# A change to a kernel

A Trainium2 kernel in Tile. Each change is traced through the code before it is run; then its result is given, and at the end why.

## The inputs

From the reference program:

~~~python
D_MODEL = 1024
BATCH = 1
SEQ = 512
DEPTH = 2
GRID_W = 64
NA_HEADS = 8
NA_HEAD_DIM = 64
NA_WIN_ROWS = 8
NA_WIN_COLS = 16
NA_W = NA_HEADS * NA_HEAD_DIM
RET_HEADS = 4
RET_QK_DIM = 128
RET_V_DIM = 256
RET_CHUNK = 128
RET_QK_W = RET_HEADS * RET_QK_DIM
RET_V_W = RET_HEADS * RET_V_DIM
ROPE_BASE = 10000.0
IN_SIZES = (NA_W, NA_W, NA_W, RET_QK_W, RET_QK_W, RET_V_W, RET_V_W, D_MODEL, D_MODEL)
IN_SPLITS = tuple(int(s) for s in np.cumsum(IN_SIZES)[:-1])
D_IN = int(sum(IN_SIZES))
D_FF = 2816
CONV_W = 3
PLE_DIM = 256
LN_EPS = 1e-5
GN_EPS = 1e-6
DEEPNORM_ALPHA = (2.0 * DEPTH) ** 0.25
DEEPNORM_BETA = (8.0 * DEPTH) ** -0.25
kernel_name = "hybrid_na2d_retention_deepnorm_encoder"
_drawn_inputs = setup_inputs
def setup_inputs(seed: int = 0) -> dict:
    key = jax.random.key(seed)
    ks = jax.random.split(key, 20)
    f32 = jnp.float32
    nrm = lambda k, shape: jax.random.normal(k, shape, f32)
    beta = DEEPNORM_BETA
    col_scale = np.ones((D_IN,), np.float32)
    col_scale[2 * NA_W:3 * NA_W] = beta
    v0 = 3 * NA_W + 2 * RET_QK_W
    col_scale[v0:v0 + RET_V_W] = beta
    gam = 1.0 - 2.0 ** (-5.0 - np.arange(RET_HEADS))
    base_logit = jnp.asarray(np.log(gam / (1.0 - gam)), f32)
    return {
        "x": nrm(ks[0], (BATCH, SEQ, D_MODEL)),
        "p": nrm(ks[1], (DEPTH, BATCH, SEQ, PLE_DIM)),
        "w_in": nrm(ks[2], (DEPTH, D_MODEL, D_IN)) * (D_MODEL ** -0.5) * jnp.asarray(col_scale),
        "na_rpb": 0.02 * nrm(ks[3], (DEPTH, NA_HEADS, 2 * NA_WIN_ROWS - 1, 2 * NA_WIN_COLS - 1)),
        "ret_decay_f": base_logit + 0.01 * nrm(ks[4], (DEPTH, RET_HEADS)),
        "ret_decay_b": base_logit + 0.01 * nrm(ks[5], (DEPTH, RET_HEADS)),
        "w_branch_a": nrm(ks[6], (DEPTH, NA_W, D_MODEL)) * (NA_W ** -0.5) * beta,
        "w_branch_b": nrm(ks[7], (DEPTH, RET_V_W, D_MODEL)) * (RET_V_W ** -0.5) * beta,
        "w_out": nrm(ks[8], (DEPTH, D_MODEL, D_MODEL)) * (D_MODEL ** -0.5) * beta,
        "ln1_g": 1.0 + 0.02 * nrm(ks[9], (DEPTH, D_MODEL)),
        "ln1_b": 0.02 * nrm(ks[10], (DEPTH, D_MODEL)),
        "w_up": nrm(ks[11], (DEPTH, D_MODEL, 2 * D_FF)) * (D_MODEL ** -0.5) * beta,
        "conv_w": nrm(ks[12], (DEPTH, CONV_W, 2 * D_FF)) * (CONV_W ** -0.5),
        "conv_b": 0.02 * nrm(ks[13], (DEPTH, 2 * D_FF)),
        "w_down": nrm(ks[14], (DEPTH, D_FF, D_MODEL)) * (D_FF ** -0.5) * beta,
        "w_ple_gate": nrm(ks[15], (DEPTH, D_MODEL, D_MODEL)) * (D_MODEL ** -0.5),
        "w_ple_proj": nrm(ks[16], (DEPTH, PLE_DIM, D_MODEL)) * (PLE_DIM ** -0.5) * beta,
        "ln2_g": 1.0 + 0.02 * nrm(ks[17], (DEPTH, D_MODEL)),
        "ln2_b": 0.02 * nrm(ks[18], (DEPTH, D_MODEL)),
    }
def setup_inputs(seed=0):
    import zlib
    import numpy as np
    out = dict(_drawn_inputs(seed))
    spreads = {}
    factors = {'na_rpb': 54.139,
     'ret_decay_f': 22.664,
     'ret_decay_b': 22.888,
     'w_branch_a': 5.787,
     'conv_b': 8.0}
    for name, (base, spread) in spreads.items():
        noise = np.random.default_rng([zlib.crc32(name.encode()), seed]).standard_normal(out[name].shape)
        drawn = base * np.exp(spread * noise) if base else spread * noise
        out[name] = __import__('jax').numpy.asarray(drawn.astype(out[name].dtype))
    for name, factor in factors.items():
        out[name] = (out[name] * factor).astype(out[name].dtype)
    return out
~~~

## The kernel

This version passes the check below. Parts that the changes do not touch are left out, as marked.

~~~python
import math
import numpy as np
import concourse.bass as bass
import concourse.tile as tile
from concourse import mybir
F32 = mybir.dt.float32
F32R = mybir.dt.float32r
AF = mybir.ActivationFunctionType
ALU = mybir.AluOpType
AX = mybir.AxisListType
P = 128
D = 1024
T = 512
DEPTH = 2
NCH = 148
DFF = 2816
NF = DFF // P
LN_EPS = 1e-5
GN_EPS = 1e-6
ALPHA = (2.0 * DEPTH) ** 0.25
RPB_PAD = 16
RPB_N = 8 * 15 * 31
N_UNIT = 27
N_RAW = 3
N_W = 3
N_TMP = 6
N_WARM = 9
UP0, DN0 = 82, 126
SEGS = (3, 4, 4)
LOOK = 3
HELD = {3: ("a", "c"), 4: ("c",)}
XT_HELD = (("t3",), ("t3", "t4"))
DEEP = 5
FILL = ("q1", "k1", "ga4", "nq0", "nk0", "q2", "ga5", "k2", "ga6", "nq1", "nk1", "q3", "ga7", "k3", "nq2", "nk2",
        "nq3", "nk3", "vn")
RET_AT = (1, 5, 9, 15)
NA_AT = (17, 19, 21, 23, 25, 27, 30, 32)
ORD = ('vector', 'scalar', 'tensor', 'gpsimd', 'sync')
RESIDENT = {(l, c) for l in range(DEPTH) for c in range(68, 72)}
VG0 = ("p0", "p1", "0a", "0c", "1a", "1c", "ga0", "0t1", "ga1", "0t2", "ga2", "0d", "0t3", "1t1", "0t4", "ga3", "1t2", "q0", "1d", "1t3", "k0", "1t4")
VG1 = ("0a", "0c", "1a", "1c", "ga0", "0t1", "ga1", "0t2", "ga2", "0d", "0t3", "1t1", "0t4", "ga3", "1t2", "q0", "1d", "1t3", "k0", "1t4")
VG = (VG0, VG1)
BOUND = ("t4a", "t4b", "p0", "tr", "p1")
VG_DEEP = 3
VG_EARLY = "d"
VG_HELD = (("0t1", "1t1", "0t2", "1t3", "0c"), ("0a", "0c", "0t1", "1t1", "1t3"))
def _ap(t, off, dims):
    return bass.AP(t.tensor, t.offset + off, [list(t.ap[0])] + [list(d) for d in dims])
class _Ordered:
    on = set()
    def __init__(self, tc, eng, name):
        self.tc, self.eng, self.name = tc, eng, name
    def __getattr__(self, op):
        f = getattr(self.eng, op)
        if self.name not in _Ordered.on:
            return f
        def g(*a, **k):
            r = f(*a, **k)
            self.tc.keep_in_program_order(r)
            return r
        return g
class _Engines:
    def __init__(self, tc):
        for n in ("vector", "scalar", "tensor", "gpsimd", "sync"):
            setattr(self, n, _Ordered(tc, getattr(tc.nc, n), n))
def _f(a):
    return a.bitcast(F32)
def trunk(tc, wpack, x_nat, x_tr, p_tr, rpb, decay, ln_par, ln_col, conv, cos_t, sin_t, dist, xi_d, zd, mask, ident_d, out):
    nc = _Engines(tc)
    _Ordered.on = set()
    from contextlib import ExitStack
    with ExitStack() as es:
        pool = lambda name, bufs, **k: es.enter_context(tc.tile_pool(name=name, bufs=bufs, **k))
# ... lines 74 to 81 left out
        pp = pool("psum", 8, space=bass.MemoryType.PSUM)
        dp = pool("scr", 1, space=bass.MemoryType.DRAM)
        cnt = [0]
        def nm(s):
            cnt[0] += 1
            return f"{s}_{cnt[0]}"
        def unit_r(s):
            return up.tile([P, 2, 512], F32R, tag="u", name=nm(s))
        def unit_f(s, shape=(P, 1024)):
            return up.tile(list(shape), F32, tag="u", name=nm(s))
        def tmp(s, n=512):
            return tp.tile([P, n], F32, tag="t", name=nm(s))
        def bank(s):
            return pp.tile([P, 512], F32, tag="b", name=nm(s))
        def small(s, n):
            return sp.tile([P, n], F32, tag=f"s{n}", name=nm(s))
        ident = cp.tile([P, P], F32, name="ident")
        dist_sb = cp.tile([P, 384], F32, name="dist_sb")
        xi_sb = cp.tile([P, 512], F32, name="xi_sb")
        zd_sb = cp.tile([P, 4], F32, name="zd_sb")
        mask_sb = cp.tile([P, 512], F32, name="mask_sb")
        cos_sb = cp.tile([P, 512], F32, name="cos_sb")
        sin_sb = cp.tile([P, 512], F32, name="sin_sb")
        mhalf = cp.tile([P, 8], F32, name="mhalf")
        nc.gpsimd.memset(mhalf, -0.5)
        def split(hi, lo, src):
            nc.scalar.copy(hi, src)
            nc.vector.tensor_sub(lo, src, _f(hi))
        class Item:
            def __init__(self, kind, src, width, pool=None, plus=None, own=None):
                self.kind, self.src, self.width, self.pool, self.plus, self.own = kind, src, width, pool, plus, own
                self.raw = self.hl = None
                self.nxt = self.early = self.block = None
# ... lines 115 to 145 left out
        def vg_items(l):
            by = {}
            for b in range(2):
                pos = {(q, j): (l, 12 * b + 2 * i + j, 0, 1024) for i, q in enumerate("acbd") for j in range(2)}
                for it in block_items(pos, {k[1:]: up for k in VG_HELD[l] if k[0] == str(b)}, VG_EARLY):
                    it.block = b
                    by.setdefault(f"{b}{it.kind}", []).append(it)
            return [it for k in VG[l] for it in (by[k] if k in by else plain_items(l, k))]
# ... lines 154 to 166 left out
        class Stream:
# ... lines 168 to 191 left out
            def add(self, it):
                l, c, o, w = it.plus
                nc.gpsimd.dma_start(it.raw[:, :w], wpack[l, c][:, o:o + w], accum_op=ALU.add)
            def flush(self, block):
                for it in self.late.pop(block):
                    self.add(it)
            def fetch(self, it, part=None):
                l, c, o, w = it.src
                if it.raw is None:
                    if it.own:
                        it.raw = up.tile([P, 1024], F32, tag="u", name=nm("raw" + it.kind))
                    else:
                        it.raw = rp.tile([P, 1024], F32, tag="raw", name=nm("raw"))
                cs = slice(0, w) if part is None else slice(part * 512, (part + 1) * 512)
                nc.sync.dma_start(it.raw[:, cs], wpack[l, c][:, o + cs.start:o + cs.stop])
                if it.plus is not None:
                    self.add(it)
            def load(self, n, part=None):
                while self.nload < min(n, len(self.seq)):
                    it = self.seq[self.nload]
                    if it.src is not None and it.kind != "t3":
                        self.fetch(it, part)
                        if it.early is not None:
                            self.fetch(it.early)
                    self.nload += part != 0
                    if part == 0:
                        return
            def prep(self, n, part=None):
                while self.nprep < min(n, len(self.seq)):
                    if part is None:
                        self.load(self.nprep + 1)
                    it = self.seq[self.nprep]
                    if it.hl is None:
                        if it.pool is xp:
                            if self.xw is None:
                                self.xw = [xp.tile([P, 8, 2, 512], F32R, tag="xt", name=nm("xw")), 0]
                            it.hl = tuple(self.xw[0][:, self.xw[1] + i].rearrange("p a b -> p (a b)") for i in range(2))
                            self.xw[1] += 2
                        else:
                            pl, th, tl = (up, "u", "u") if it.pool is not None else (wp, "hi", "lo")
                            it.hl = (pl.tile([P, 1024], F32R, tag=th, name=nm("hi")), pl.tile([P, 1024], F32R, tag=tl, name=nm("lo")))
                    hi, lo = it.hl
                    cs = slice(0, it.width) if part is None else slice(part * 512, (part + 1) * 512)
                    split(hi[:, cs], lo[:, cs], it.raw[:, cs])
                    if part == 0:
                        return
                    if it.nxt is not None:
                        it.nxt.raw = it.raw
                        if it.nxt.kind == "t1" and it.nxt.block in self.late:
                            self.late[it.nxt.block].append(it.nxt)
                        else:
                            self.add(it.nxt)
                    it.raw = None
                    self.nprep += 1
            def get(self, ahead=None):
                if ahead is None:
                    n, room = self.nget + 1, N_W - (self.seq[self.nget].pool is None)
                    while n < min(len(self.seq), self.nget + 1 + self.deep):
                        it = self.seq[n]
                        if it.pool is None:
# ... lines 252 to 258 left out
                else:
                    self.prep(self.nget + 1 + ahead)
                self.load(self.nprep + LOOK)
                it = self.seq[self.nget]
                w, it.hl = it.hl, None
                self.nget += 1
                return w
        ws = Stream()
        def mm3(ps, lh, ll, rh, rl, start, stop, more=False):
            nc.tensor.matmul(ps, lh, rh, start=start, stop=False, skip_group_check=more)
            nc.tensor.matmul(ps, lh, rl, start=False, stop=False, skip_group_check=more)
            nc.tensor.matmul(ps, ll, rh, start=False, stop=stop, skip_group_check=more)
        def gemm_t(xs, nk=8, wt=None, off=0):
            hi, lo = ws.get() if wt is None else wt
            ps = bank("gt")
            for k in range(nk):
                c = slice(off + k * P, off + (k + 1) * P)
                xh, xl = xs(k)
                mm3(ps, hi[:, c], lo[:, c], xh, xl, k == 0, k == nk - 1)
            return ps
        def gn_part(ps, lh, w, c, t, nchunk):
            hi, lo = w
            for kk in range(2):
                k = 2 * c + kk
                r = slice(kk * 512, (kk + 1) * 512)
                mm3(ps, lh(k, 0, t), lh(k, 1, t), hi[:, r], lo[:, r], k == 0, k == 2 * nchunk - 1)
        def gemm_n(lh, nchunk, pss, upto=None, post=None, ahead=lambda c: None):
            pss += [bank("gn") for _ in range(4)]
            for c in range(nchunk if upto is None else upto):
                w = ws.get(ahead(c))
                for t in range(4):
                    gn_part(pss[t], lh, w, c, t, nchunk)
                    if post is not None and c == nchunk - 1:
                        post(t, pss[t])
                yield
        def gemm_n_tok(lh, nchunk, pss, first):
            w = [ws.get(ahead=nchunk - 1 - c) for c in range(first, nchunk)]
            for t in range(4):
                if t >= len(pss):
                    pss.append(bank("gn"))
                for c in range(first, nchunk):
                    gn_part(pss[t], lh, w[c - first], c, t, nchunk)
                yield t
        def drain(g):
            for _ in g:
                pass
        def rstd_of(var, eps, n):
            v = small("ve", n)
            nc.vector.tensor_scalar_add(v, var, eps)
            r = small("rstd", n)
            nc.gpsimd.tensor_tensor(r, v, mhalf[:, :n], ALU.pow)
            return r
        def to_xt(xt, z, t):
            for h in range(2):
                ps = bank("tr")
                for k in range(4):
                    nc.tensor.transpose(ps[:, k * P:(k + 1) * P], z[:, (4 * h + k) * P:(4 * h + k + 1) * P], ident)
                s3 = ps.rearrange("p (k c) -> p k c", c=P)
                split(xt[:, 4 * h:4 * h + 4, 0, t * P:(t + 1) * P], xt[:, 4 * h:4 * h + 4, 1, t * P:(t + 1) * P], s3)
        def ln_consts(l, which):
            g = unit_f("lng")
            b = unit_f("lnb")
            nc.sync.dma_start(g, ln_par[l, 2 * which:2 * which + 1, :].to_broadcast([P, D]))
            nc.sync.dma_start(b, ln_par[l, 2 * which + 1:2 * which + 2, :].to_broadcast([P, D]))
            return g, b
        def ln_tile(z, st, g, b, parts):
            mv = small("mv", 2)
            nc.vector.bn_aggr(mv, st)
            r = rstd_of(mv[:, 1:2], LN_EPS, 1)
            nc.vector.scalar_tensor_tensor(z, z, mv[:, 0:1], g, op0=ALU.subtract, op1=ALU.mult)
            for i in range(parts):
                c = slice(i * D // parts, (i + 1) * D // parts)
                nc.vector.scalar_tensor_tensor(z[:, c], z[:, c], r, b[:, c], op0=ALU.mult, op1=ALU.add)
        def proj_ln(lh, nchunk, z, add, g, b, done, follow):
            st = [sp.tile([P, 2, 6], F32, tag="bn", name=nm("bn")) for _ in range(4)]
            def half(t, cb, ps):
                zz = z[t][:, cb * 512:(cb + 1) * 512]
                add(zz, ps)
                nc.vector.bn_stats(st[t][:, cb, :], zz)
            n1 = nchunk - 4
            deep = 4 + follow
            drain(gemm_n(lh, nchunk, [], post=lambda t, ps: half(t, 0, ps), ahead=lambda c: max(2, deep - 2 * (nchunk + n1 - 1 - c))))
            pss = []
            drain(gemm_n(lh, nchunk, pss, upto=n1, ahead=lambda c: max(2, deep - 2 * (n1 - 1 - c))))
            for t in gemm_n_tok(lh, nchunk, pss, nchunk - 4):
                half(t, 1, pss[t])
                ln_tile(z[t], st[t], g, b, 2 if t == 3 else 1)
                if t:
                    done(t - 1)
        warm = tp.tile([P, 512], mybir.dt.bfloat16, tag="t", name="warm")
        nc.vector.memset(warm, 0.0)
        wps = bank("warm")
        for _ in range(N_WARM):
            nc.tensor.matmul(wps, warm[:, :P], warm, start=True, stop=True)
        xt = xp.tile([P, 8, 2, 512], F32R, tag="xt", name="xt_0")
        xf = {}
        def x_load(h, q, kp, part=slice(0, 2)):
            if (h, kp) not in xf:
                xf[h, kp] = unit_f("xf", (P, 2, 2, 256))
            nc.sync.dma_start(xf[h, kp][:, part, q, :], x_tr[h, q, kp][:, part, :])
        def x_split(h, q, kp, part=slice(0, 2)):
            ts, k0 = slice(h * 256, (h + 1) * 256), 4 * q + 2 * kp
            r = slice(k0 + part.start, k0 + part.stop)
            split(xt[:, r, 0, ts], xt[:, r, 1, ts], xf[h, kp][:, part, q, :])
        _Ordered.on = set(ORD)
        ws.late = {0: [], 1: []}
        pst = unit_f("pst")
        for i in range(2):
            nc.sync.dma_start(pst[:, i * 512:(i + 1) * 512], p_tr[0][:, i * 512:(i + 1) * 512])
            ws.load(1, part=i)
        ws.load(2)
        ptr = {0: [unit_r("ptr") for _ in range(2)]}
        for q in range(2):
            for kp in range(2):
                x_load(0, q, kp)
                ws.load(3 + 2 * q + kp)
        for i in range(2):
            split(ptr[0][i][:, 0, :], ptr[0][i][:, 1, :], pst[:, i * 512:(i + 1) * 512])
            ws.prep(1, part=i)
        def first_half():
            for q in range(2):
                for kp in range(2):
                    x_split(0, q, kp)
                yield
        def second_half():
            ws.load(10)
            for q in range(2):
                for kp in range(2):
                    x_load(1, q, kp)
            ws.load(11)
            nc.sync.dma_start(dl, decay.to_broadcast([P, NDL]))
            nc.sync.dma_start(zd_sb, zd)
            nc.sync.dma_start(cos_sb, cos_t)
            nc.sync.dma_start(sin_sb, sin_t)
            nc.sync.dma_start(xi_sb, xi_d.to_broadcast([P, 512]))
            nc.sync.dma_start(dist_sb, dist)
            nc.sync.dma_start(ident, ident_d)
            nc.sync.dma_start(mask_sb, mask)
            yield
            for q in range(2):
                for kp in range(2):
                    x_split(1, q, kp)
            yield
            yield from decay_logs()
            yield
        NDL = DEPTH * 8
        lgs = cp.tile([P, NDL], F32, name="lgs")
        dl = cp.tile([P, NDL], F32, name="dl_0")
        nlg = cp.tile([P, NDL], F32, name="nlg")
        zeta = cp.tile([P, DEPTH * 4, 4], F32, name="zeta")
        def decay_logs():
            e, den, s2, acc = (cp.tile([P, NDL], F32, name=f"dl_{i}") for i in range(1, 5))
            nc.vector.tensor_scalar_mul(e, dl, -1.0)
            nc.vector.tensor_tensor(e, e, dl, ALU.min)
            nc.scalar.activation(e, e, AF.Exp)
            yield
            nc.vector.tensor_scalar_add(den, e, 2.0)
            nc.vector.reciprocal(den, den)
            nc.vector.tensor_mul(e, e, den)
            nc.vector.tensor_mul(s2, e, e)
            nc.vector.memset(acc, 1.0 / 21.0)
            for d in range(19, 0, -2):
                nc.vector.tensor_mul(acc, acc, s2)
                nc.vector.tensor_scalar_add(acc, acc, 1.0 / d)
            nc.vector.scalar_tensor_tensor(acc, e, 2.0, acc, op0=ALU.mult, op1=ALU.mult)
            nc.vector.tensor_scalar_min(dl, dl, 0.0)
            nc.vector.tensor_sub(lgs, dl, acc)
            nc.vector.tensor_scalar_mul(nlg, lgs, -1.0)
            for l in range(DEPTH):
                for h in range(4):
                    for d in range(2):
                        i = 8 * l + 4 * d + h
                        nc.vector.tensor_scalar_mul(zeta[:, 4 * l + h, 2 * d:2 * d + 2], zd_sb[:, 2 * d:2 * d + 2], lgs[:, i:i + 1])
            yield
            nc.scalar.activation(zeta, zeta, AF.Exp)
        scr = dp.tile([T, D], F32, name="x_scr")
        rscr = dp.tile([DEPTH, T, D], F32, name="r_scr")
        def ple_in(l):
            pst = unit_f("pst")
            nc.sync.dma_start(pst, p_tr[l])
            ptr[l] = [unit_r("ptr") for _ in range(2)]
            for k in range(2):
                split(ptr[l][k][:, 0, :], ptr[l][k][:, 1, :], pst[:, k * 512:(k + 1) * 512])
        def ple_half(l, cb):
            def keep(t, ps):
                r = tmp("pp")
                nc.scalar.copy(r, ps)
                nc.sync.dma_start(rscr[l][t * P:(t + 1) * P, cb * 512:(cb + 1) * 512], r)
            drain(gemm_n(lambda k, s, t: ptr[l][k][:, s, t * P:(t + 1) * P], 1, [], post=keep))
        gscr = dp.tile([8, P, 512], F32, name="g_scr")
        pending = None
        for l in range(DEPTH):
            xs = lambda k: (xt[:, k, 0, :], xt[:, k, 1, :])
            lhx = lambda k, s, t: xt[:, k, s, t * P:(t + 1) * P]
            Vh, Vl, G, qr, kr, qx, kf, wx = ({} for _ in range(8))
            ybt = {}
            def v_tile(hp, t, src):
                if (hp, t // 2) not in Vh:
                    Vh[hp, t // 2] = unit_r("vh")
                    Vl[hp, t // 2] = unit_r("vl")
                split(Vh[hp, t // 2][:, t % 2, :], Vl[hp, t // 2][:, t % 2, :], src)
            def g_tile(hp, t, ng):
                if (hp, t // 2) not in G:
                    G[hp, t // 2] = unit_f("g", (P, 2, 512))
                nc.scalar.activation(G[hp, t // 2][:, t % 2, :], ng, AF.Silu, scale=-1.0)
            def vg_sums(xf):
                S = {k: (up.tile([P, 4, 256], F32R, tag="u", name=nm("sh")), up.tile([P, 4, 256], F32R, tag="u", name=nm("sl")))
                     for k in ("t1", "t2", "t3", "d")}
                op = dict(op0=ALU.mult, op1=ALU.subtract)
                v = lambda t: t.rearrange("p (k c) -> p k c", k=2)
                f = {}
                def parts(kind):
                    for kp in range(2):
                        r = slice(2 * kp, 2 * kp + 2)
                        nc.scalar.copy(S[kind][0][:, r, :], v(f[kind, kp]))
                    for kp in range(2):
                        r = slice(2 * kp, 2 * kp + 2)
                        nc.vector.tensor_sub(S[kind][1][:, r, :], v(f[kind, kp]), _f(S[kind][0][:, r, :]))
                for kp in range(2):
                    f["t1", kp] = tmp("s1")
                    nc.vector.tensor_sub(v(f["t1", kp]), xf[1, kp][:, :, 1, :], xf[1, kp][:, :, 0, :])
                parts("t1")
                yield S
                for kp in range(2):
                    f["t2", kp] = tmp("s2")
                    nc.vector.scalar_tensor_tensor(v(f["t2", kp]), v(f["t1", kp]), -1.0, xf[0, kp][:, :, 0, :], **op)
                parts("t2")
                yield
                for kp in range(2):
                    f["d", kp] = tmp("s4")
                    nc.vector.scalar_tensor_tensor(v(f["d", kp]), v(f["t2", kp]), -1.0, xf[0, kp][:, :, 1, :], **op)
                parts("d")
                yield
                for kp in range(2):
                    f["t3", kp] = tmp("s3")
                    nc.vector.tensor_sub(v(f["t3", kp]), xf[0, kp][:, :, 0, :], xf[1, kp][:, :, 0, :])
                parts("t3")
                yield
            def vg(steps):
                u, v, keep = {}, {}, {}
                two = lambda name: [bank(name) for _ in range(2)]
                S = None
                def product(kind, ps, first):
                    lh = {"a": lambda k, s, i: xt[:, k, s, i * P:(i + 1) * P],
                          "c": lambda k, s, i: xt[:, 4 + k, s, i * P:(i + 1) * P],
                          "t4": lambda k, s, i: xt[:, 4 + k, s, 256 + i * P:256 + (i + 1) * P]}.get(kind)
                    if lh is None:
                        lh = lambda k, s, i: S[kind][s][:, k, i * P:(i + 1) * P]
                    for j in range(2):
                        hi, lo = ws.get()
                        for i in range(2):
                            for kk in range(2):
                                k, r = 2 * j + kk, slice(kk * 512, (kk + 1) * 512)
                                mm3(ps[i], lh(k, 0, i), lh(k, 1, i), hi[:, r], lo[:, r], first and k == 0, k == 3, not first)
                def copies(ps, name):
                    out = [tmp(name) for _ in range(2)]
                    for i in range(2):
                        nc.scalar.copy(out[i], ps[i])
                    return out
                ws.deep = VG_DEEP
                for key in VG[l]:
                    for g in steps.get(key, ()):
                        r = next(g, None)
                        S = r if isinstance(r, dict) else S
# ... lines 523 to 526 left out
                    if kind == "a":
                        u[hp] = two("u")
                        product(kind, u[hp], True)
                        p1 = keep[hp, "p1"] = copies(u[hp], "p1")
                        if 0 in ws.late:
                            behind = small("behind", 1)
                            nc.gpsimd.tensor_tensor(behind, p1[0][:, :1], p1[0][:, :1], ALU.subtract)
                            ws.flush(0)
                    elif kind == "c":
                        w = two("w")
                        product(kind, w, True)
                        p1 = keep.pop((hp, "p1"))
                        for i, t in enumerate(p1):
                            nc.vector.tensor_add(t, t, w[i])
                        for i, t in enumerate(p1):
                            v_tile(hp, i, t)
                    elif kind == "t1":
                        v[hp] = two("v")
                        product(kind, v[hp], True)
                        if hp == 0:
                            ws.flush(1)
                        p5 = unit_f("p5", (P, 2, 512))
                        keep[hp, "p5"] = [p5[:, i] for i in range(2)]
                        for i in range(2):
                            nc.scalar.copy(p5[:, i], v[hp][i])
                    elif kind == "t2":
                        product(kind, u[hp], False)
                        keep[hp, "u2"] = copies(u[hp], "u2")
                    elif kind == "d":
                        product(kind, v[hp], False)
                        for i, t in enumerate(keep.pop((hp, "u2"))):
                            nc.vector.tensor_add(t, t, v[hp][i])
                            g_tile(hp, i, t)
                    elif kind == "t3":
                        product(kind, u[hp], False)
                        for i, t in enumerate(keep.pop((hp, "p5"))):
                            nc.vector.tensor_add(t, t, u[hp][i])
                            g_tile(hp, 2 + i, t)
                    else:
                        product(kind, u[hp], False)
                        for i in range(2):
                            v_tile(hp, 2 + i, u[hp][i])
            def rotated(t1, ps, sc):
                t2 = tmp("t2")
                if sc is None:
                    nc.vector.tensor_mul(t1, ps, cos_sb)
                    nc.vector.tensor_mul(t2[64:128], ps[0:64], sin_sb[0:64])
                    nc.vector.tensor_mul(t2[0:64], ps[64:128], sin_sb[64:128])
                else:
                    op = dict(op0=ALU.mult, op1=ALU.mult)
                    nc.vector.scalar_tensor_tensor(t1, ps, sc, cos_sb, **op)
                    nc.vector.scalar_tensor_tensor(t2[64:128], ps[0:64], sc, sin_sb[0:64], **op)
                    nc.vector.scalar_tensor_tensor(t2[0:64], ps[64:128], sc, sin_sb[64:128], **op)
                nc.vector.tensor_add(t1, t1, t2)
                u = unit_r("qk")
                split(u[:, 0, :], u[:, 1, :], t1)
                return u
            def decays(h):
                w = unit_f("wx", (P, 2, 512))
                lf, lb = 8 * l + h, 8 * l + 4 + h
                W = w[:, 0, :384]
                nc.vector.tensor_scalar_mul(W, dist_sb, nlg[:, lb:lb + 1])
                nc.vector.scalar_tensor_tensor(W, dist_sb, lgs[:, lf:lf + 1], W, op0=ALU.mult, op1=ALU.min)
                nc.scalar.activation(W, W, AF.Exp)
                nc.scalar.activation(w[:, 1, 0:256], xi_sb[:, 0:256], AF.Exp, scale=lgs[:, lb:lb + 1])
                nc.scalar.activation(w[:, 1, 256:512], xi_sb[:, 256:512], AF.Exp, scale=lgs[:, lf:lf + 1])
                return w
            kfs = {}
            def gate_a(m):
                sg = tmp("sga")
                nc.scalar.activation(sg, gemm_t(xs), AF.Sigmoid)
                nc.sync.dma_start(gscr[m], sg)
            def q_head(h):
                wx[h] = decays(h)
                t1 = tmp("t1")
                qr[h] = rotated(t1, gemm_t(xs), None)
                nc.vector.tensor_mul(t1, t1, wx[h][:, 1, :])
                u = qx[h] = unit_r("qx")
                split(u[:, 0, :], u[:, 1, :], t1)
            def k_head(h):
                if h % 2 == 0:
                    kfs[h // 2] = unit_f("kf", (P, 2, 512))
                kf[h] = kfs[h // 2][:, h % 2, :]
                kr[h] = rotated(kf[h], gemm_t(xs), P ** -0.5)
            def ret_head(h):
                q, k, k1, W = qr.pop(h), kr.pop(h), kf.pop(h), wx.pop(h)[:, 0, :]
                A = []
                for c in range(2):
                    ps = bank("s")
                    n = slice(c * 256, (c + 1) * 256)
                    for i in range(2):
                        m = slice((2 * c + 1 - i) * P, (2 * c + 2 - i) * P)
                        mm3(ps[:, i * 256:(i + 1) * 256], k[:, 0, m], k[:, 1, m], q[:, 0, n], q[:, 1, n], True, True)
                    ta = tmp("ta")
                    nc.vector.tensor_mul(ta.rearrange("p (i n) -> p i n", i=2), ps.rearrange("p (i n) -> p i n", i=2),
                                         _ap(W, 0, [[128, 2], [1, 256]]))
# ... lines 623 to 629 left out
                for j in range(4):
# ... lines 631 to 633 left out
                    nc.vector.scalar_tensor_tensor(kz[:, 1, c], ps[:, c], z, _f(kz[:, 0, c]), op0=ALU.mult, op1=ALU.subtract)
                yield
                hc = slice((h % 2) * 256, (h % 2 + 1) * 256)
                vh, vl, gg = (lambda j, x=x: x[h // 2, j // 2][:, j % 2, hc] for x in (Vh, Vl, G))
# ... lines 638 to 644 left out
                split(su[:, 0, :], su[:, 1, :], ps)
                yield
                yb = unit_f("yb", (P, 4, 256))
                qq = qx.pop(h)
                for tq in range(2):
# ... lines 650 to 660 left out
                    st = sp.tile([P, 2, 6], F32, tag="bn", name=nm("gn"))
                    mv = sp.tile([P, 2, 2], F32, tag="gmv", name=nm("gmv"))
# ... lines 663 to 666 left out
                    for i in range(2):
# ... lines 668 to 670 left out
                        nc.vector.tensor_scalar_mul(y, y, r[:, i:i + 1])
                yield
                for dv in range(2):
                    ps = bank("ybt")
# ... lines 675 to 678 left out
                    ybt[2 * h + dv] = u
                yield
            qn, kn, kl, vn = {}, {}, {}, {}
            HALVES = ((slice(0, 64), slice(64, 128)), (slice(64, 128), slice(0, 64)))
            xc = {}
            def column_tiles(k):
                for kk in (k, k + 1):
                    xc[kk] = unit_r("xc")
                    for i in range(2):
                        nc.scalar.copy(xc[kk][:, i, :].rearrange("p (t r c) -> p r t c", t=4, c=16),
                                       xt[:, kk, i, :].rearrange("p (r t c) -> p r t c", t=4, c=16))
            def na_q(m):
                ps = gemm_t(xs)
                qs = tmp("qs")
                nc.scalar.activation(_ap(qs, 0, [[16, 8], [128, 3], [1, 16]]), _ap(ps, 8, [[64, 8], [16, 3], [1, 16]]),
                                     AF.Copy, scale=0.125)
                nc.scalar.activation(_ap(qs, 384, [[16, 8], [8, 2], [1, 8]]), _ap(ps, 0, [[64, 8], [56, 2], [1, 8]]),
                                     AF.Copy, scale=0.125)
                u = qn[m] = unit_r("qn")
                for i, (a, b) in enumerate(HALVES):
                    nc.scalar.copy(u[a, i, :], qs[a])
                    nc.vector.tensor_sub(u[b, i, :], qs[a], _f(u[a, i, :]))
            def na_k(m):
                ps = gemm_t(xs)
                u = kn[m] = unit_r("kn")
                w = kl[m] = unit_r("kl")
                for i, (a, b) in enumerate(HALVES):
                    nc.scalar.copy(u[a, i, :], ps[a])
                    nc.scalar.copy(u[b, i, :], ps[a])
                    nc.vector.tensor_sub(w[a, i, :], ps[a], _f(u[a, i, :]))
                    nc.vector.tensor_sub(w[b, i, :], ps[a], _f(u[a, i, :]))
            def na_v():
                def lhc(k, s, t):
                    if k % 2 == 0 and k < 6 and k + 2 not in xc:
                        column_tiles(k + 2)
                    return xc[k][:, s, t * P:(t + 1) * P]
                def vn_tile(t, ps):
                    u = vn[t] = up.tile([P, 8, 2, 64], F32R, tag="u", name=nm("vn"))
                    split(u[:, :, 0, :], u[:, :, 1, :], ps.rearrange("p (h f) -> p h f", f=64))
                yield from gemm_n(lhc, 4, [], post=vn_tile)
            ya, yat = {}, {}
            def na_head(h):
                m, rr = h // 2, (h % 2) * 64
                tb = bp.tile([P, 249], F32, tag="tb", name=nm("tb"))
                nc.sync.dma_start(tb, rpb[l, h])
                B = bp.tile([P, 512], F32, tag="B", name=nm("B"))
                for o, off, st in ((0, 0, 16), (256, 8, 0)):
                    v3 = lambda x: x[:, o:o + 256].rearrange("p (b r j) -> p b r j", b=2, j=16)
                    nc.vector.tensor_add(v3(B), _ap(tb, off, [[st, 2], [31, 8], [1, 16]]), v3(mask_sb))
                S = unit_f("S")
                q, k, kw = qn[m], kn[m], kl[m]
                hs = slice(rr, rr + 64)
                def kv(a, g):
                    return _ap(a, 16 * g if g < 3 else 0, [[16 if g < 3 else 48, 2], [64, 8], [1, 16]])
# ... lines 733 to 754 left out
                for g in range(4):
                    nc.vector.tensor_scalar_mul(S[:, g * 256:(g + 1) * 256], S[:, g * 256:(g + 1) * 256], rc[:, g:g + 1])
                yield
                order = [(0, 0), (3, 0), (0, 1), (1, 0), (1, 1), (2, 0), (2, 1), (3, 1)]
                pt = []
                for b in range(2):
                    ps = bank("pt")
                    for i in range(4):
                        g, bb = order[4 * b + i]
                        nc.tensor.transpose(ps[:, i * P:(i + 1) * P], S[:, g * 256 + bb * P:g * 256 + (bb + 1) * P], ident)
                    u = unit_r("pt")
                    split(u[:, 0, :], u[:, 1, :], ps)
                    pt.append(u)
                yield
                po = bank("na")
                ov = {0: _ap(po, 0, [[384, 2], [1, P]]), 1: po[:, 0:256], 2: po[:, 128:384], 3: po[:, 256:512]}
                for i, kt in enumerate((1, 3, 2, 0)):
                    c = slice((kt % 2) * 256, (kt % 2) * 256 + 256)
                    lv = vn[kt][:, h, :, :].rearrange("p s f -> p (s f)")
                    for sp_ in range(2):
                        nc.tensor.matmul(ov[kt], lv, pt[kt // 2][:, sp_, c], start=i == 0 and sp_ == 0, stop=i == 3 and sp_ == 1)
                if h % 2 == 0:
                    ya[m] = tmp("ya")
                yl = tmp("yl")
                nc.scalar.copy(yl[0:64], po[64:128])
                nc.vector.tensor_add(ya[m][hs], po[0:64], yl[0:64])
                if h % 2:
                    u = yat[m] = unit_r("yat")
                    for o, dims, so, sdims in ((8, [[64, 8], [16, 3], [1, 16]], 0, [[16, 8], [128, 3], [1, 16]]),
                                               (0, [[64, 8], [56, 2], [1, 8]], 384, [[16, 8], [8, 2], [1, 8]])):
                        split(_ap(u[:, 0, :], o, dims), _ap(u[:, 1, :], o, dims), _ap(ya[m], so, sdims))
                yield
            sab = {}
            def gates():
                for m in range(8):
                    sab[m] = unit_f("sab", (P, 2, 512))
                    nc.scalar.activation(sab[m][:, 1, :], gemm_t(xs), AF.Sigmoid)
                    yield
                    bb = gemm_t(lambda k: (ybt[k][:, 0, :], ybt[k][:, 1, :]))
                    nc.vector.tensor_mul(sab[m][:, 1, :], bb, sab[m][:, 1, :])
                    yield
            fill = {"q": q_head, "k": k_head, "nq": na_q, "nk": na_k, "ga": gate_a, "p": lambda cb: ple_half(l, cb)}
            sums = vg_sums(xf)
            if l == 0:
                rest, head = second_half(), first_half()
                vg({"p1": [head], "0a": [head], "0c": [rest], "1c": [sums, rest], "0t1": [sums], "ga1": [sums], "ga2": [sums, rest], "0d": [rest], "0t3": [rest]})
            else:
                ws.late = {1: []}
                rest = pending(2, xt, xf)
                vg({"1a": [rest], "1c": [sums, rest], "0t1": [sums], "ga1": [sums], "ga2": [sums]})
            _Ordered.on = set()
            ws.deep = DEEP
            plan = {}
            def at(slot, g):
                plan.setdefault(slot, []).append(g)
            for h, s0 in enumerate(RET_AT):
                g = ret_head(h)
                for i in (0, 2, 3, 5):
                    at(s0 + i, g)
            for h in range(8):
                g = na_head(h)
                for i, s0 in enumerate((20, 22, 25)):
                    at(s0 - 20 + NA_AT[h], g)
            def fillers():
                for i, f in enumerate(FILL):
                    if f == "vn":
                        yield from na_v()
                        continue
                    if FILL[i + 1:i + 2] == ("vn",):
                        column_tiles(0)
                    fill[f[:-1]](int(f[-1]))
                    yield
                yield from gates()
            fl = fillers()
            slot = 0
            while True:
                for g in plan.pop(slot, []):
                    next(g)
                slot += 1
                if next(fl, 0) == 0:
                    break
            assert not plan, plan
            xsrc = x_nat if l == 0 else scr
            xn = []
            for t in range(4):
                z = unit_f("xn")
                nc.sync.dma_start(z, xsrc[t * P:(t + 1) * P, :])
                xn.append(z)
            mt = []
            for m in range(8):
                if m % 2 == 0:
                    wa = ws.get()
                ba = gemm_t(lambda k: (yat[k][:, 0, :], yat[k][:, 1, :]), nk=4, wt=wa, off=(m % 2) * 512)
                sa, sb = sab[m][:, 0, :], sab[m][:, 1, :]
                if m % 4 == 0:
                    for i in range(m, m + 4):
                        nc.sync.dma_start(sab[i][:, 0, :], gscr[i])
                nc.vector.tensor_mul(sa, ba, sa)
                nc.vector.tensor_add(sa, sa, sb)
# ... lines 854 to 862 left out
            xt = xp.tile([P, 8, 2, 512], F32R, tag="xt", name=nm("x1t"))
            def add_res(zz, ps):
                nc.vector.scalar_tensor_tensor(zz, zz, ALPHA, ps, op0=ALU.mult, op1=ALU.add)
            done1 = lambda t: to_xt(xt, xn[t], t)
            proj_ln(lambda k, s, t: mt[k][:, s, t * P:(t + 1) * P], 4, xn, add_res, g1, b1, done1, 3)
            R = [unit_f("R") for _ in range(4)]
            for t in range(4):
                nc.sync.dma_start(R[t], rscr[l][t * P:(t + 1) * P, :])
            for cb in range(2):
                c = slice(cb * 512, (cb + 1) * 512)
                def ple_tile(t, ps):
                    sg = tmp("psg")
                    nc.scalar.activation(sg, ps, AF.Sigmoid)
                    nc.vector.tensor_mul(R[t][:, c], R[t][:, c], sg)
                    nc.vector.scalar_tensor_tensor(R[t][:, c], xn[t][:, c], ALPHA, R[t][:, c], op0=ALU.mult, op1=ALU.add)
                if cb:
                    drain(gemm_n(lhx, 4, [], post=ple_tile))
                    continue
                pss = [bank("gn") for _ in range(4)]
                w = [ws.get(), ws.get()]
                for i in range(2):
                    for t in range(3):
# ... lines 885 to 888 left out
                for i in range(2, 4):
                    w = ws.get()
                    for t in range(4):
                        gn_part(pss[t], lhx, w, i, t, 4)
                        if i == 3:
                            ple_tile(t, pss[t])
            cw = bp.tile([P, 2 * NF, 4], F32, tag="cw", name=nm("cw"))
            nc.sync.dma_start(cw, conv[l])
            last = l == DEPTH - 1
            _Ordered.on = set(ORD)
            def up_tile(i):
                half = []
                for ab in range(2):
                    ps = gemm_t(xs)
                    ci = ab * NF + i
                    a = tmp("ca")
                    nc.scalar.activation(a, ps, AF.Identity, bias=cw[:, ci, 3:4], scale=cw[:, ci, 1:2])
                    nc.vector.scalar_tensor_tensor(a[:, 1:], ps[:, :-1], cw[:, ci, 0:1], a[:, 1:], op0=ALU.mult, op1=ALU.add)
# ... lines 907 to 914 left out
            st = [sp.tile([P, 2, 6], F32, tag="bn", name=nm("bn")) for _ in range(4)]
            for s, n in enumerate(SEGS):
                a11, k2, sa, sb, sums = {}, {}, {}, {}, []
                def s_parts(p, g1, g2):
                    ta, tb = tmp("ta"), tmp("tb")
                    op = dict(op0=ALU.mult, op1=ALU.subtract)
                    nc.vector.tensor_sub(ta[:, H1], g2[:, H2], g1[:, H2])
                    nc.vector.scalar_tensor_tensor(tb[:, H1], ta[:, H1], -1.0, g1[:, H1], **op)
                    nc.vector.tensor_sub(tb[:, H2], g1[:, H1], g1[:, H2])
                    nc.vector.scalar_tensor_tensor(ta[:, H2], tb[:, H1], -1.0, g2[:, H1], **op)
                    sa[p], sb[p] = unit_r("sa"), unit_r("sb")
                    split(sa[p][:, 0, :], sa[p][:, 1, :], ta)
                    split(sb[p][:, 0, :], sb[p][:, 1, :], tb)
                for p in range(n):
                    g1 = up_tile(tile)
                    if p % 2 == 0:
                        a11p = up.tile([P, 2, 2, 256], F32R, tag="u", name=nm("a11"))
# ... lines 932 to 936 left out
                    split(k2[p][:, 0, :], k2[p][:, 1, :], g2)
                    sums.append((p, g1, g2))
                    if p < n - 1:
                        s_parts(*sums.pop())
                fin = s == len(SEGS) - 1
                lhs = {
                    "a": lambda p, h, i: a11[p][:, h, i * P:(i + 1) * P],
                    "c": lambda p, h, i: k2[p][:, h, i * P:(i + 1) * P],
                    "t1": lambda p, h, i: sa[p][:, h, i * P:(i + 1) * P],
                    "d": lambda p, h, i: sa[p][:, h, 256 + i * P:256 + (i + 1) * P],
                    "t2": lambda p, h, i: sb[p][:, h, i * P:(i + 1) * P],
                    "t3": lambda p, h, i: sb[p][:, h, 256 + i * P:256 + (i + 1) * P],
                    "t4": lambda p, h, i: k2[p][:, h, 256 + i * P:256 + (i + 1) * P],
                }
                def product(kind, ps, first):
                    drain(products(kind, ps, first))
                def products(kind, ps, first):
                    lh = lhs[kind]
                    w = []
                    if kind == "t4":
                        w = [ws.get(), ws.get()]
                        order = [(j, kk, i) for i in range(2) for j in range(2) for kk in range(2)]
                    else:
                        order = [(j, kk, i) for j in range(2) for i in range(2) for kk in range(2)]
                    for o, (j, kk, i) in enumerate(order):
                        if kind == "t4" and o == 4:
                            yield
                        p = 2 * j + kk
                        if p >= n:
                            continue
                        if j == len(w):
                            w.append(ws.get())
                        hi, lo = w[j]
                        r = slice(kk * 512, (kk + 1) * 512)
                        mm3(ps[i], lh(p, 0, i), lh(p, 1, i), hi[:, r], lo[:, r], first and p == 0, p == n - 1, not first)
                    yield
                def into(t, c, ps, op=ALU.add):
                    nc.vector.tensor_tensor(R[t][:, c], R[t][:, c], ps, op)
                def stats(t, cb):
                    if fin:
                        nc.vector.bn_stats(st[t][:, cb, :], R[t][:, (N1, N2)[cb]])
                if fin and last:
                    g2c, b2c = ln_consts(l, 1)
                if fin and not last:
                    gb = cp.tile([P, 2, 8], F32, name="gb")
                    nc.sync.dma_start(gb, ln_col[l])
                mv, rs, nmr = {}, {}, {}
                def moments(t):
                    mv[t] = small("mv", 2)
                    nc.vector.bn_aggr(mv[t], st[t])
                    rs[t] = rstd_of(mv[t][:, 1:2], LN_EPS, 1)
                def norm(t, R=R):
                    nc.vector.tensor_scalar(R[t], R[t], mv[t][:, 0:1], rs[t], op0=ALU.subtract, op1=ALU.mult)
                def norm_gb(t, R=R):
                    nmr = small("nmr", 1)
                    nc.vector.scalar_tensor_tensor(nmr, mv[t][:, 0:1], -1.0, rs[t], op0=ALU.mult, op1=ALU.mult)
                    nc.scalar.activation(R[t], R[t], AF.Identity, bias=nmr, scale=rs[t])
                    nc.gpsimd.tensor_tensor(R[t], R[t], g2c, ALU.mult)
                    if t == 0:
                        norm_gb_end(t)
                def norm_gb_end(t, R=R):
                    eng = nc.gpsimd if t == 0 else nc.vector
                    eng.tensor_tensor(R[t], R[t], b2c, ALU.add)
                    nc.sync.dma_start(out[t * P:(t + 1) * P, :], R[t])
                def norm_g(t, R=R):
                    nc.vector.scalar_tensor_tensor(R[t], R[t], mv[t][:, 0:1], g2c, op0=ALU.subtract, op1=ALU.mult)
                def norm_b(t, R=R):
                    for c in (N1, N2):
                        nc.vector.scalar_tensor_tensor(R[t][:, c], R[t][:, c], rs[t], b2c[:, c], op0=ALU.mult, op1=ALU.add)
                        nc.sync.dma_start(out[t * P:(t + 1) * P, c], R[t][:, c])
                def out_pair(t, xt, xf, R=R):
                    h = t // 2
                    for k in range(4):
                        if k % 2 == 0:
                            xf[h, k // 2] = unit_f("xf", (P, 2, 2, 256))
                        ps = bank("tr")
                        f = xf[h, k // 2][:, k % 2]
# ... lines 1014 to 1016 left out
                        for q in range(2):
                            kk = k + 4 * q
                            nc.scalar.activation(f[:, q, :], ps[:, q * 256:(q + 1) * 256], AF.Identity, bias=gb[:, 1, kk:kk + 1], scale=gb[:, 0, kk:kk + 1])
                    yield
                    for k in range(4):
                        ts = slice(t * P, (t + 2) * P)
                        split(xt[:, k:k + 5:4, 0, ts], xt[:, k:k + 5:4, 1, ts], xf[h, k // 2][:, k % 2])
                    yield
                two = lambda name: [bank(name) for _ in range(2)]
                u, v = two("u"), two("v")
# ... lines 1027 to 1068 left out
                for k in BOUND if not last else ("t4a", "t4b"):
                    if k[0] == "p":
                        ple_half(l + 1, int(k[1]))
                    elif k == "tr":
                        ws.xw = None
                        xt = xp.tile([P, 8, 2, 512], F32R, tag="xt", name=nm("xt"))
# ... lines 1075 to 1091 left out
def _stat(w):
    K, N = w.shape
    return w.reshape(K // P, P, N // P, P).transpose(2, 1, 0, 3).reshape(N // P, P, K)
def _mov(w):
    K, N = w.shape
    return w.reshape(K // 256, 2, P, N // 512, 512).transpose(3, 0, 2, 1, 4).reshape(N // 512, K // 256, P, 1024)
def _blocks(w):
    q = w.reshape(NF // 2, 2, P, 2, 512)
    piece = lambda k, p0, p1: q[p0:p1, "ab".find(k) < 0 and 1 or 0, :, int(k in "bd")].transpose(1, 0, 2).reshape(P, -1)
    ch, p0 = [], 0
    for n in SEGS:
        if n == 4:
            ch += [piece(k, p0 + 2 * j, p0 + 2 * j + 2) for k in "acbd" for j in range(2)]
        else:
            ch += [piece(k, p0, p0 + 2) for k in "acbd"]
            ch += [np.concatenate([piece(k, p0 + 2, p0 + 3) for k in kk], axis=1) for kk in ("ac", "bd")]
        p0 += n
    return ch
# ... lines 1110 to 1136 left out
def _rpb_windows(rpb):
    flat = np.pad(rpb.reshape(DEPTH, RPB_N), ((0, 0), (RPB_PAD, RPB_PAD)))
    h = np.arange(8)[:, None, None, None] * 465
    rq = np.arange(8)[None, :, None, None]
    u = np.arange(16)[None, None, :, None]
    idx = RPB_PAD + h + (7 - rq) * 31 + 7 - u + np.arange(249)
    return flat[:, idx.reshape(8, P, 249)]
def _consts():
# ... lines 1145 to 1159 left out
    mk = lambda v: np.tile(np.where(v, 0.0, -1e30).astype(f).reshape(P, 2, 1, 16), (1, 1, 8, 1)).reshape(P, 256)
    mask = np.concatenate([mk(vi), mk(ve)], 1)
    return cos_t, sin_t, dist, xi, zd, mask, np.eye(P, dtype=f)
def kernel(x, p, w_in, na_rpb, ret_decay_f, ret_decay_b, w_branch_a, w_branch_b, w_out,
# ... lines 1164 to 1166 left out
    A = lambda v: np.asarray(v)
# ... lines 1168 to 1188 left out
    args = [nc.dram_tensor(f"in_{k}", v.shape, F32, kind="ExternalInput").ap() for k, v in arr.items()]
    o = nc.dram_tensor("out_0", (T, D), F32, kind="ExternalOutput").ap()
# ... lines 1191 to 1195 left out
~~~

## The check

Each version is built for the chip and then run in the instruction-level simulator with its race detector on. The run must end, and the outputs must be finite and agree with the reference within bounds. A version can fail by a data race, a semaphore race, a deadlock, NaN or inf, wrong values, a read of memory that it has not written, or a refusal by the build. The simulator fills memory that was never written with NaN and refuses most reads of bytes that still belong to an earlier tile. Tile gives a tile its slot at its first write; tiles of one tag take their slots in the order in which the code first writes them, while other ready work may be reordered; a deadlock over slots is found when the kernel is built.

## Change 1, to the kernel above

~~~diff
--- before.py
+++ after.py
@@ -372,6 +372,9 @@
             for kp in range(2):
                 x_load(0, q, kp)
                 ws.load(3 + 2 * q + kp)
+        for q in range(2):
+            for kp in range(2):
+                x_load(1, q, kp)
         for i in range(2):
             split(ptr[0][i][:, 0, :], ptr[0][i][:, 1, :], pst[:, i * 512:(i + 1) * 512])
             ws.prep(1, part=i)
@@ -382,9 +385,6 @@
                 yield
         def second_half():
             ws.load(10)
-            for q in range(2):
-                for kp in range(2):
-                    x_load(1, q, kp)
             ws.load(11)
             nc.sync.dma_start(dl, decay.to_broadcast([P, NDL]))
             nc.sync.dma_start(zd_sb, zd)
@@ -440,11 +440,16 @@
             for k in range(2):
                 split(ptr[l][k][:, 0, :], ptr[l][k][:, 1, :], pst[:, k * 512:(k + 1) * 512])
         def ple_half(l, cb):
+            if cb == 0:
+                pk[:] = [unit_f("pp") for _ in range(4)]
             def keep(t, ps):
-                r = tmp("pp")
-                nc.scalar.copy(r, ps)
-                nc.sync.dma_start(rscr[l][t * P:(t + 1) * P, cb * 512:(cb + 1) * 512], r)
+                nc.scalar.copy(pk[t][:, cb * 512:(cb + 1) * 512], ps)
             drain(gemm_n(lambda k, s, t: ptr[l][k][:, s, t * P:(t + 1) * P], 1, [], post=keep))
+        pk = []
+        def ple_keep(l):
+            for t in range(4):
+                nc.sync.dma_start(rscr[l][t * P:(t + 1) * P, :], pk[t])
+            yield
         gscr = dp.tile([8, P, 512], F32, name="g_scr")
         pending = None
         for l in range(DEPTH):
@@ -797,11 +802,11 @@
             sums = vg_sums(xf)
             if l == 0:
                 rest, head = second_half(), first_half()
-                vg({"p1": [head], "0a": [head], "0c": [rest], "1c": [sums, rest], "0t1": [sums], "ga1": [sums], "ga2": [sums, rest], "0d": [rest], "0t3": [rest]})
+                vg({"p1": [head], "0a": [head], "1a": [ple_keep(l)], "0c": [rest], "1c": [sums, rest], "0t1": [sums], "ga1": [sums], "ga2": [sums, rest], "0d": [rest], "0t3": [rest]})
             else:
                 ws.late = {1: []}
                 rest = pending(2, xt, xf)
-                vg({"1a": [rest], "1c": [sums, rest], "0t1": [sums], "ga1": [sums], "ga2": [sums]})
+                vg({"0c": [ple_keep(l)], "1a": [rest], "1c": [sums, rest], "0t1": [sums], "ga1": [sums], "ga2": [sums]})
             _Ordered.on = set()
             ws.deep = DEEP
             plan = {}
~~~

### Trace

1. The hunks in order.
 - Hunk 1 adds four `x_load(1, q, kp)` calls after the four `x_load(0, ...)` calls. They touch `xf[1, 0]` and `xf[1, 1]`, tag `"u"`, shape [128, 2, 2, 256], on the sync queue.
 - Hunk 2 removes the same four calls from `second_half`, between `ws.load(10)` and `ws.load(11)`.
 - Hunk 3 replaces `tmp("pp")` (tag `"t"`, 6 slots) with a list `pk` of four tag `"u"` tiles [128, 1024]. `keep` writes one 512-column half of each. The store moves to the new `ple_keep(l)`, one DMA per `t` into `rscr[l][t*P:(t+1)*P, :]`.
 - Hunk 4 schedules `ple_keep(0)` at key `1a` and `ple_keep(1)` at key `0c`.

2. Hunk 1: who writes `xf[1, kp]`, and who reads it? `x_load` creates the tile when `(h, kp) not in xf`. For q=0 it writes `[:, 0:2, 0, :]` and for q=1 `[:, 0:2, 1, :]`, so both q halves of both tiles are filled. The source `x_tr[h, q, kp]` is an external input and needs no producer. The readers are `x_split(1, q, kp)` in the second step of `second_half` (key `1c`) and `vg_sums`, whose first step also runs at `1c`. Both come later in program order, under the same dictionary `xf` passed as `vg_sums(xf)`. Each tile is still loaded once. This closes.

3. Hunk 2: does anything lean on the removed calls? `ws.load(10)` and `ws.load(11)` are now adjacent, and `load` only fetches while `nload < n`. A fetch that must await a raw slot stood in the same order before. The constants `dl`, `zd_sb` and the rest follow with unchanged contents. No wait leaves with the block, since Tile derives waits from accesses.

4. Hunk 3: is `pk` bound and whole when used? `pk = []` runs in `trunk` before the layer loop; `ple_half` is first called inside `vg`. `pk[:] = [...]` mutates the list and creates no local. With cb=0, `keep` writes columns 0:512 for t=0..3. With cb=1 the same tiles take columns 512:1024, because the list is rebuilt only `if cb == 0`. Together they cover all 1024 columns, 4096 bytes per partition, which equals a `unit_f` tile.

5. Which tiles does each generator see? A generator body runs at `next`, not at creation.
 - Layer 0: `VG0` starts `p0, p1, 0a, 0c, 1a`. Both halves are written by the time `1a` is reached, and `ple_keep(0)` stores rows 0:128, 128:256, 256:384 and 384:512 of `rscr[0]`.
 - Layer 1: `BOUND` is `t4a, t4b, p0, tr, p1`, so `ple_half(1, 0)` and `ple_half(1, 1)` run at the end of layer 0. `pk` then holds layer 1's tiles, and `VG1` reaches `0c` second. `ple_keep(1)` stores them in `rscr[1]`. Layer 0's tiles were stored long before the rebind.
 - The yield gives None, and `S = r if isinstance(r, dict) else S` leaves `S` alone.

6. Does the store race with the copies or with the later load? Each DMA reads a tile that ScalarE wrote in two pieces, and Tile tracks that read after write. `R[t]` is loaded by `nc.sync.dma_start(R[t], rscr[l][...])`. The Trainium skill's DMA page warns that two DMAs on one queue are not ordered, so the completion semaphore must be awaited. `rscr` is a pool tile, so the dependency is tracked as before, with the same rows and columns. A ScalarE copy from PSUM to SBUF in fp32 is legal, and the DMA has no PSUM operand.

7. Can the new tag `"u"` tiles deadlock? N_UNIT is 27; the pool line is left out, so 27 slots is taken from the constant. `_Ordered.on` holds all five engines in program order here. A cycle therefore needs more than 27 tiles live at some program point.
 - Layer 0, at key `0c`: `xf` 4, `pk` 4, hi/lo of the two held `0c` items 4. Raw tiles taken from `up` by `own` depend on the unprinted `block_items`; allowing 2 chains and 2 early `d` pieces for each of two blocks gives 8. The two `ptr` tiles are done after `p1`. That is 20, and `v_tile` adds 2 for 22.
 - At `1a` the store is issued before the product, so the four `pk` slots do not outlive that key. The later `vg_sums` tiles (2 per kind), `p5` and G meet the old demand. `xf[1, *]` merely begins earlier, and its end is unchanged.

8. The layer 1 boundary is tighter. At `p0`, `t4b` is over, so the segment's `a11`, `k2`, `sa` and `sb` are dead. Live tiles are `R` 4, `ptr[1]` 2 and `pk` 4. Stream lookahead of DEEP=5 reaches `p1, 0a, 0a, 0c, 0c`, four held items at 2 units, 8. Raw `own` tiles are perhaps 4 to 6. That gives 22 to 24. At `tr`, `out_pair(0, ...)` takes `xf[0, 0]` and `xf[0, 1]`, 2 more, for 24 to 26.

9. After `tr`, `R[0]` and `R[1]` are finished and `ptr` ends with `p1`. At `0a` the held pieces drain. At `0c` the store of `pk` is issued before `out_pair`'s second pair takes `xf[1, *]` at `1a`. The peak stays at or under 27 by this estimate. `block_items`, part of `get` and the boundary code are left out, so the exact number cannot be formed.

10. Can the store itself be stuck behind a sync instruction that needs its slot? Sync runs in order, so a weight load ahead of the store that took a `"u"` slot would have to find one free. By steps 7 to 9 at least one remains at each such point, and raw loads of tag `"raw"` do not use `"u"`. The old tag `"t"` loses four live copies per half, which only loosens its six slots.

11. Values: the same fp32 numbers reach `rscr`, in wider rows. No rounding step, operand dtype or accumulation flag moved.

12. Forecast. No ordering, coverage or naming fault was found. The riskiest new access is the longer life of `pk` over the layer boundary against 27 `"u"` slots; it is ended by `"0c": [ple_keep(l)]`, ahead of `"1a": [rest]`. The remaining doubt is a slot deadlock there, through unprinted holders. The version is expected to pass.

Verdict before the run: it passes the check (chance of passing: 77 in 100).

### Result

The version deadlocked.

~~~text
DeadlockException: Deadlock detected!
Tile raw_12_128 (needed by I-129, InstDMACopy from kernel.py::58) is waiting for a slot of tag 'raw' of pool 'raw' (bufs=3); all of that tag's slots are held by raw_11_125, raw_3_108, raw_4_112.
Tile tb_454_2648 (needed by I-2649, InstDMACopy from kernel.py::728) is waiting for a slot of tag 'tb' of pool 'bias' (bufs=2); all of that tag's slots are held by tb_388_2310, tb_428_2512.
If the tiles on a line above must be live at the same time, raise bufs= for their tag or give some of them another tag.
  line 1196, in kernel: with tile.TileContext(nc) as tc:
~~~

## Trying a fix

The first line says that `raw_12`, the sixth weight load, needs a fourth `raw` slot; `raw_3` (`p0`), `raw_4` (`p1`) and `raw_11` hold the three. `raw_3` is released only by the splits of `ws.prep(1, part=i)`. In ScalarE order these follow the first write of `ptr[0][0]`, a tag `u` tile. The added `x_load(1, q, kp)` lines stand before it, so the first writes of `xf[1, kp]`, also tag `u`, must come first. Those are sync DMAs queued behind `raw_12`, which closes the circle. The `tb_454` line, held by `tb_388` and `tb_428`, is likely fallout from heads that cannot run. A repair must put the early loads behind the writes that release `raw_3`. Moving them just below that loop does so and keeps them early.

~~~diff
--- before.py
+++ after.py
@@ -373,10 +373,10 @@
                 x_load(0, q, kp)
                 ws.load(3 + 2 * q + kp)
+        for i in range(2):
+            split(ptr[0][i][:, 0, :], ptr[0][i][:, 1, :], pst[:, i * 512:(i + 1) * 512])
+            ws.prep(1, part=i)
         for q in range(2):
             for kp in range(2):
                 x_load(1, q, kp)
-        for i in range(2):
-            split(ptr[0][i][:, 0, :], ptr[0][i][:, 1, :], pst[:, i * 512:(i + 1) * 512])
-            ws.prep(1, part=i)
         def first_half():
             for q in range(2):
~~~

The `ptr` tiles now take their `u` slots without awaiting `xf[1, kp]`, so `ws.prep(1, part=i)` frees `raw_3`, `raw_12` loads, and the four x loads follow on sync. The loads still precede `vg`, so every reader finds them. The remaining risk is a second deadlock that the first one hid: the four `pk` tiles across the layer boundary beside `R`, `ptr`, held weights and unprinted `own` tiles, close to 27 `u` slots. Chance of passing: 70 in 100.

The patched version passed the check.

The run confirms that the ring ran through the order of the `u` first writes and that no slot shortage stops the build; it tests no hunk alone, and nothing was run on a chip. The patch cures the fault for the check: sync keeps its order, and the early loads stay early. The try's "must" is too strict: with the other lines, the queue and the tags left as they are, the early loads have to stand either after the first writes of the `ptr` tiles or ahead of the load that waits for a `raw` slot. Placing `x_load(1, q, kp)` above the loop with `ws.load(3 + 2 * q + kp)` would likely also do, untested.

## Why change 1 failed

The rule is the check's stated slot order, that tiles of one tag are first written in code order, together with the program order that `_Ordered.on = set(ORD)` already imposes on the engines. Before the change the sixth load also waited for its slot, but no new `"u"` tile was first written on sync between that load and the `ptr` splits, so the splits could run and free the slot.

On a chip. The build stops while the instructions are being ordered, so no program exists and nothing reaches a chip.

The trace in hindsight. Step 7 went wrong: "A cycle therefore needs more than 27 tiles live at some program point." That counts one tag's capacity and leaves out the order of first writes, which ties tag `"u"` to the sync queue even with free slots. Step 2 checked `xf[1, kp]` for coverage and readers. It did not ask what stands before those DMAs on sync, or which `"u"` tiles are first written after them. Step 3 looked at `ws.load(10)` and `ws.load(11)`, but no step ran `ws.load(3 + 2 * q + kp)` to 6 against `N_RAW = 3`. Step 10 dismissed the link with "raw loads of tag `"raw"` do not use `"u"`". Step 12 placed the remaining doubt in the life of `pk` over the layer boundary, where the patched version, which keeps `pk` as the change wrote it, met no deadlock.

The lines `ws.load(...)`, `x_load(1, q, kp)`, `split(ptr[0][i]...)`, `ws.prep(1, part=i)`, read in that order, show the ring.

To carry over. When a load is moved earlier on an in-order queue, list what already waits on that queue for a slot. Then list which tiles of the moved tile's tag are now first written after it, and check whether freeing that slot depends on one of them, even when the tag has free slots.
